# A change to a kernel

A Trainium2 kernel in raw Bass for eight cores. Each change is traced through the code before it is run; then its result is given, and at the end why.

## The inputs

From the reference program:

~~~python
D_MODEL = 2048
BATCH = 1
SEQ = 256
DEPTH = 1
CHUNK = 64
MEM_LEN = 256
Q_BLOCK = 128
TOKEN_BLOCK = 128
EPS = 1e-6
ROPE_THETA = 10000.0
A_WIDTH = D_MODEL // 2
A_HEADS = 8
A_HEAD_DIM = A_WIDTH // A_HEADS
IDX_HEADS = 16
IDX_DIM = 64
TOP_K_MAX = 256
POOL_WIDTH = D_MODEL // 4
POOL_WINDOWS = (2, 4, 8, 16)
POOL_GROUP = POOL_WIDTH // 4
M_WIDTH = D_MODEL // 4
M_HEADS = 4
M_HEAD_DIM = M_WIDTH // M_HEADS
IN_SPLITS = (A_WIDTH, A_WIDTH, A_WIDTH, IDX_HEADS * IDX_DIM, IDX_DIM, IDX_HEADS, POOL_WIDTH, M_WIDTH)
IN_WIDTH = 3 * A_WIDTH + IDX_HEADS * IDX_DIM + IDX_DIM + IDX_HEADS + POOL_WIDTH + M_WIDTH
MIX_WIDTH = A_WIDTH + POOL_WIDTH + M_WIDTH
PEER_HEADS = 8
N_KEYS = 128
N_EXPERTS = N_KEYS * N_KEYS
PEER_TOPK = 16
PEER_KEY_DIM = 256
kernel_name = 'hybrid_dsa_pool_mem_peer_block'
_drawn_inputs = setup_inputs
def setup_inputs(seed: int = 0) -> dict:
    key = jax.random.key(seed)
    ks = jax.random.split(key, 20)
    f32 = jnp.float32
    def nrm(k, shape, scale):
        return jax.random.normal(k, shape, f32) * scale
    def gain(k, shape):
        return 1.0 + 0.02 * jax.random.normal(k, shape, f32)
    L = DEPTH
    return {
        'x': jax.random.normal(ks[0], (BATCH, SEQ, D_MODEL), f32),
        'mem': jax.random.normal(ks[1], (BATCH, MEM_LEN, D_MODEL), f32),
        'attn_norm_gain': gain(ks[2], (L, D_MODEL)),
        'w_in': nrm(ks[3], (L, D_MODEL, IN_WIDTH), D_MODEL ** -0.5),
        'q_norm_gain': gain(ks[4], (L, A_HEAD_DIM)),
        'k_norm_gain': gain(ks[5], (L, A_HEAD_DIM)),
        'pool_w': nrm(ks[6], (L, len(POOL_WINDOWS), POOL_GROUP, POOL_GROUP), POOL_GROUP ** -0.5),
        'pool_scale': gain(ks[7], (L, POOL_WIDTH)),
        'mem_norm_gain': gain(ks[8], (L, D_MODEL)),
        'w_mem_kv': nrm(ks[9], (L, D_MODEL, 2 * M_WIDTH), D_MODEL ** -0.5),
        'mq_norm_gain': gain(ks[10], (L, M_HEAD_DIM)),
        'mk_norm_gain': gain(ks[11], (L, M_HEAD_DIM)),
        'w_out': nrm(ks[12], (L, MIX_WIDTH, D_MODEL), MIX_WIDTH ** -0.5),
        'ffn_norm_gain': gain(ks[13], (L, D_MODEL)),
        'peer_w_q': nrm(ks[14], (L, D_MODEL, PEER_HEADS * PEER_KEY_DIM), D_MODEL ** -0.5),
        'peer_sub_keys_1': nrm(ks[15], (L, N_KEYS, PEER_KEY_DIM // 2), (PEER_KEY_DIM // 2) ** -0.5),
        'peer_sub_keys_2': nrm(ks[16], (L, N_KEYS, PEER_KEY_DIM // 2), (PEER_KEY_DIM // 2) ** -0.5),
        'peer_u': nrm(ks[17], (L, N_EXPERTS, D_MODEL), D_MODEL ** -0.5),
        'peer_v': nrm(ks[18], (L, N_EXPERTS, D_MODEL), 0.5),
    }
def setup_inputs(seed=0):
    import zlib
    import numpy as np
    out = dict(_drawn_inputs(seed))
    spreads = {}
    factors = {'q_norm_gain': 14.053,
     'k_norm_gain': 11.666,
     'mem_norm_gain': 6.411,
     'mq_norm_gain': 6.713,
     'mk_norm_gain': 7.367,
     'pool_scale': 8.0,
     'ffn_norm_gain': 5.012}
    for name, (base, spread) in spreads.items():
        noise = np.random.default_rng([zlib.crc32(name.encode()), seed]).standard_normal(out[name].shape)
        drawn = base * np.exp(spread * noise) if base else spread * noise
        out[name] = jnp.asarray(drawn.astype(out[name].dtype))
    for name, factor in factors.items():
        out[name] = (out[name] * factor).astype(out[name].dtype)
    return out
~~~

## The kernel

This version passes the check below. Parts that the changes do not touch are left out, as marked.

~~~python
from contextlib import ExitStack
import concourse.bass as bass
from concourse import mybir
import numpy as np
F32 = mybir.dt.float32
F32R = mybir.dt.float32r
U32 = mybir.dt.uint32
ALU = mybir.AluOpType
ACT = mybir.ActivationFunctionType
AX_X = mybir.AxisListType.X
CORES = 8
P = 128
D = 2048
S = 256
T = S // CORES
J = P // T
SB = S // P
KT = D // P
C = D // J
HALF = C // 2
EPS = 1e-6
A_HEADS, M_HEADS, IDX_HEADS, DH = 8, 4, 16, 128
POOL_WINDOWS = (2, 4, 8, 16)
PEER_HEADS, N_KEYS, TOPK = 8, 128, 16
N_EXPERTS = N_KEYS * N_KEYS
GROUPS = PEER_HEADS // J
PICKS = GROUPS * TOPK
ENGINES, MOVED, ROOM = 16, 2, 3
SHARED = (8, 4)
NOWHERE = 65536.0
SEL_W = T + J * T
KI_W = 64 + IDX_HEADS
ATT_TOPK = 64
ATT_SCALE = 128.0 ** -0.5
IDX_SCALE = 64.0 ** -0.5
NOT_ADMISSIBLE = -1e38
TAKEN = -3e38
MASKED = -1e30
EARLY = [("gain_a", KT)]
SEL = [("sel", SEL_W)]
LATE = [("gain_m", KT), ("adm", S // 64), ("rope_k", SB * 2 * 64), ("rope_q", 2 * 64),
        ("iota", TOPK), ("pool_w", J * P), ("keys", 2 * N_KEYS), ("lower_engines", ENGINES + 1), ("pad_late", 11)]
SPREAD = [("head_gain", 4 * DH), ("pool_scale", P), ("resid", C), ("ident", P)]
WIDTH = dict(EARLY + SEL + LATE + SPREAD)
FIRST, N_EARLY, N_CONST = {}, 0, 0
for _name, _w in EARLY + SEL + LATE + SPREAD:
    FIRST[_name] = N_CONST
    N_CONST += _w
N_EARLY = FIRST["sel"]
N_LATE, N_SPREAD = FIRST["sel"] + SEL_W, FIRST["head_gain"]
UNITS = []
for _i in range(8):
    UNITS += [("k", _i), ("o1", 2 * _i), ("o1", 2 * _i + 1)]
UNITS += [("o2", _i) for _i in range(3)] + [("km", 0)] + [("o2", _i) for _i in range(3, 8)] + [("km", 1)]
UNITS += [("v", _i) for _i in range(8)]
UNITS += [("wo", _i) for _i in range(2)] + [("km", 2)] + [("wo", _i) for _i in range(2, 5)] + [("km", 3)] + [("wo", _i) for _i in range(5, 12)]
UNITS += [("vm", _i) for _i in range(4)] + [("wo", _i) for _i in range(12, KT)]
UNITS += [(f"wq{_g}", _i) for _g in range(GROUPS) for _i in range(8)]
N_WEIGHTS = len(UNITS)
UNITS += [(f"u{_g}", _i) for _g in range(GROUPS) for _i in range(TOPK)]
V1_TILES = [("v1", _i) for _i in range(MOVED, 10)] + [("moved", _i) for _i in range(ROOM)] + [("v1", _i) for _i in range(10, TOPK)]
UNITS += [("v0", _i) for _i in range(TOPK)] + V1_TILES
AT = {u: n for n, u in enumerate(UNITS)}
IS_U = [u[0] in ("u0", "u1") for u in UNITS]
PE_COUNT = [sum(not x for x in IS_U[:n + 1]) for n in range(len(UNITS))]
U_COUNT = [sum(IS_U[:n + 1]) for n in range(len(UNITS))]
UNIT = 2048
SLOTS = 10
EXTRA_BEFORE = {AT["km", 1]: ["ownT", "kz", "kT"], AT["v", 0]: ["x_rows0", "x_rows1"],
                AT["vm", 0]: ["mem_rows0", "mem_rows1"]}
EXTRA = [x for n in sorted(EXTRA_BEFORE) for x in EXTRA_BEFORE[n]]
SLOT_OF, FREED, LOADS = [], [], []
NOT_GATHERED = [SLOTS + EXTRA.index(x) for x in ("mem_rows0", "mem_rows1")]
def _assign_slots():
    free = [(i, None) for i in range(SLOTS)]
    done = 0
    for n in range(len(UNITS)):
        if n >= N_WEIGHTS:
            free = [x for x in free if x[0] not in NOT_GATHERED]
        while not free:
            free += [(SLOTS + EXTRA.index(x), x) for x in EXTRA_BEFORE.get(done, [])]
            if n < N_WEIGHTS or SLOT_OF[done] not in NOT_GATHERED:
                free.append((SLOT_OF[done], done))
            done += 1
        at, freed = free.pop(0)
        SLOT_OF.append(at)
        FREED.append(freed)
        LOADS.append(sum(SLOT_OF[m] == at for m in range(n + 1) if (m < N_WEIGHTS) == (n < N_WEIGHTS)))
_assign_slots()
def build(nc, a, out):
    with ExitStack() as ctx:
        def sb(name, shape, dt=F32):
            return ctx.enter_context(nc.sbuf_tensor(name, shape, dt))[tuple(slice(None) for _ in shape)]
        def sem(name):
            return ctx.enter_context(nc.semaphore(name))
        ring = sb("ring", [P, SLOTS, UNIT])
        x_rows = sb("x_rows", [P, SB, D])
        mem_rows = sb("mem_rows", [P, SB, D])
        with ExitStack() as split:
            def sb_split(name, shape):
                return split.enter_context(nc.sbuf_tensor(name, shape, F32R))[tuple(slice(None) for _ in shape)]
# ... lines 102 to 117 left out
        def const(name):
            return cst[:, FIRST[name]:FIRST[name] + WIDTH[name]]
# ... lines 120 to 127 left out
        keys = const("keys").rearrange("p (w n) -> p w n", w=2)
        iota, pool_scale, resid, lower_engines = const("iota"), const("pool_scale"), const("resid"), const("lower_engines")
        x_own, x_junk = x_rows[:, SB - 1, :], mem_rows[:, 0, :]
        mem_junk = tmp[:, :, :].rearrange("p a n -> p (a n)")
# ... lines 132 to 185 left out
        def routing(g):
            r = region_r[:, g, :]
            at = [0]
            def take(n):
                at[0] += n
                return r[:, at[0] - n:at[0]]
            return {
# ... lines 193 to 199 left out
                "ab_f": take(32).rearrange("p (w k) -> p w k", w=2),
                "sel": take(512).rearrange("p (w k m) -> p w k m", w=2, k=TOPK),
                "i12": take(32).rearrange("p (w k) -> p w k", w=2),
                "e": take(16).bitcast(U32), "g": take(16), "sum": take(1), "inv": take(1),
                "h": take(16), "act": take(16), "w": take(16),
            }
        routed = [routing(g) for g in range(GROUPS)]
        spread_w = [spare_b[:, 512 * (g + 1):512 * (g + 2)].rearrange("p (k t) -> p k t", k=TOPK) for g in range(GROUPS)]
        listed = mem_rows[:, :, :].rearrange("p b d -> p (b d)")
        numbers, place_of = kiz[:, :, :].rearrange("p b f -> p (b f)"), fold[:, 0:PICKS]
# ... lines 210 to 216 left out
        def cols(g):
            return slice(TOPK * (GROUPS - 1 - g), TOPK * (GROUPS - g))
        def shares(g):
            return slice(SHARED[0] * g, SHARED[0] * g + SHARED[g])
        qcs_flat, kidup_flat = qcs[:, :, :, :].rearrange("p n g f -> p (n g f)"), kidup[:, :, :].rearrange("p b f -> p (b f)")
        at_share = [qcs_flat[:, 128 * g:128 * g + SHARED[g] * TOPK].rearrange("p (s k) -> p s k", s=SHARED[g]) for g in range(GROUPS)]
        at_value = [kidup_flat[:, 128 * g:128 * g + SHARED[g] * TOPK].rearrange("p (s k) -> p s k", s=SHARED[g]) for g in range(GROUPS)]
        to_tile = [score[:, :].rearrange("p (s k) -> p s k", s=SHARED[0]),
                   kiT[:, 0:SHARED[1] * TOPK].rearrange("p (s k) -> p s k", s=SHARED[1])]
        to_row = [tmp[:, 0, :].rearrange("p (s r) -> p s r", s=SHARED[0]), tmp[:, 1, 0:SHARED[1] * P].rearrange("p (s r) -> p s r", s=SHARED[1])]
        to_token = [region_b[:, 1024 * i:1024 * (i + 1)] for i in range(2)]
        result = own1
        w_ki_flat = w_ki[:, :, :].rearrange("p k n -> p (k n)")
        to_place = w_ki_flat[:, 0:MOVED * ROOM * P].rearrange("p (m c r) -> p m c r", m=MOVED, c=ROOM)
        spread_moved = w_ki_flat[:, 768:768 + ROOM * T].rearrange("p (c t) -> p c t", c=ROOM)
        tiny = w_ki_flat[:, 864:]
        n_bounds = ENGINES + 1
        dropped, step_up, spare_rows, most, least = (tiny[:, i:i + 1] for i in range(5))
        excess, bounds, bounds_u = tiny[:, 16:16 + n_bounds], tiny[:, 40:40 + n_bounds], tiny[:, 64:64 + n_bounds].bitcast(U32)
        per_engine, even = tiny[:, 88:88 + ENGINES], tiny[:, 104:104 + n_bounds]
        is_below = tiny[:, 128:128 + MOVED * ENGINES].rearrange("p (m e) -> p m e", m=MOVED)
        bound_below = tiny[:, 160:160 + MOVED * ENGINES].rearrange("p (m e) -> p m e", m=MOVED)
        on_engine, first_of, nth, half, later_tile, in_tile, upper, target = (tiny[:, 192 + MOVED * i:192 + MOVED * (i + 1)] for i in range(8))
        tile_target = tiny[:, 208:208 + MOVED * ROOM].rearrange("p (m c) -> p m c", m=MOVED)
        moved_row, unfilled = tiny[:, 216:216 + MOVED], tiny[:, 220:220 + ROOM]
        half_row, half_at = tiny[:, 228:230].bitcast(U32), tiny[:, 232:234]
        moved_expert = tiny[:, 224:224 + ROOM].bitcast(U32)
        acc = ctx.enter_context(nc.psum_tensor("acc", [P, 4 * 512], F32))
        bank = [acc[:, i * 512:(i + 1) * 512] for i in range(4)]
        bank += [ctx.enter_context(nc.psum_tensor(f"bank{i}", [P, 512], F32))[:, :] for i in range(4, 8)]
# ... lines 247 to 282 left out
        gelu_done, act_ready = sem("gelu_done"), sem("act_ready")
        iotas_done, list_psum, list_evac, v_marked = (sem(x) for x in ("iotas_done", "list_psum", "list_evac", "v_marked"))
        to_token_ready, to_token_used, shared_psum = (sem(x) for x in ("to_token_ready", "to_token_used", "shared_psum"))
        balance_ready, balance_psum = sem("balance_ready"), sem("balance_psum")
        last_half_in, half_summed = sem("last_half_in"), sem("half_summed")
        result_done, out_done = sem("result_done"), sem("out_done")
        dve_step = sem("dve_step")
# ... lines 290 to 297 left out
        def slot(n):
            return place[SLOT_OF[n]]
        def slot_free(engine, n):
            m = FREED[n]
            if m in last_use:
                engine.wait_ge(*last_use[m])
            elif m is not None and IS_U[m]:
                engine.wait_ge(u_used, U_COUNT[m])
            elif m is not None:
                engine.wait_ge(pe_used, PE_COUNT[m])
        def unit_there(engine, n):
            filled = slot_in if n < N_WEIGHTS else gathered
            engine.wait_ge(filled[SLOT_OF[n]], 16 * LOADS[n])
        def quad(j):
            return slice(j * T, (j + 1) * T)
# ... lines 313 to 327 left out
                    sp.wait_ge(score_psum, 1)
                    sp.wait_ge(qm_ssq_done, 1)
                    sp.dma_start(late_rows[:, 0:C + P], a["gain_f"]).then_inc(rows_in, 16)
                if n in (5, 6):
                    b = n - 5
                    if b == 0:
                        sp.wait_ge(ssq_done, SB)
                    sp.dma_start(mem_rows[:, b, :], a["mem"][b * P:(b + 1) * P, :]).then_inc(mem_in[b], 16)
            sp.wait_ge(result_done, 2)
            sp.dma_start(out[:, HALF:C], result[:, HALF:C]).then_inc(out_done, 16)
            sp.wait_ge(out_done, 32)
        @block.gpsimd
        def _(pool):
            pool.iota(score[:, 0:P], [[1, P]], base=0, channel_multiplier=-1, allow_small_or_imprecise_dtypes=True).then_inc(iotas_done, 1)
            pool.wait_ge(h_done, 1)
            pool.iota(numbers, [[1, P]], base=0, channel_multiplier=0, allow_small_or_imprecise_dtypes=True)
            pool.iota(place_of, [[P, PICKS]], base=0, channel_multiplier=1, allow_small_or_imprecise_dtypes=True).then_inc(iotas_done, 1)
            for g in range(GROUPS):
                pool.wait_ge(experts_ready, g + 1)
                for k in range(TOPK):
                    n = AT[f"u{g}", k]
                    slot_free(pool, n)
                    pool.indirect_dma_start(
                        out=slot(n), out_offset=None, in_=a["u"],
                        in_offset=bass.IndirectOffsetOnAxis(ap=routed[g]["e"][:, k:k + 1], axis=0),
                    ).then_inc(gathered[SLOT_OF[n]], 16)
            def gather_v(n, row):
                slot_free(pool, n)
                pool.indirect_dma_start(
                    out=slot(n), out_offset=None, in_=a["v"],
                    in_offset=bass.IndirectOffsetOnAxis(ap=row, axis=0),
                    bounds_check=N_EXPERTS - 1, oob_is_err=False,
                ).then_inc(gathered[SLOT_OF[n]], 16)
            pool.wait_ge(v_marked, 1)
            for k in range(TOPK):
                at = cols(0).start + k
                gather_v(AT["v0", k], v_expert[:, at:at + 1])
            pool.wait_ge(v_marked, 2)
            for name, k in V1_TILES[:-1]:
                at = cols(1).start + k
                gather_v(AT[name, k], moved_expert[:, k:k + 1] if name == "moved" else v_expert[:, at:at + 1])
            n = AT[V1_TILES[-1]]
            slot_free(pool, n)
            for h in range(2):
                pool.indirect_dma_start(
                    out=slot(n)[:, h * D // 2:(h + 1) * D // 2], out_offset=None, in_=a["v"].rearrange("n (h d) -> (n h) d", h=2),
                    in_offset=bass.IndirectOffsetOnAxis(ap=half_row[:, h:h + 1], axis=0),
                    bounds_check=2 * N_EXPERTS - 1, oob_is_err=False,
                ).then_inc(last_half_in if h else gathered[SLOT_OF[n]], 16)
        @block.tensor
        def _(pe):
            mm, tr = nc.tensor.matmul, nc.tensor.transpose
            def used(ins):
                ins.then_inc(pe_used, 1)
            def transpose_x():
                for m in range(8):
                    b, k0 = m // 4, 4 * (m % 4)
                    if m % 4 == 0:
                        pe.wait_ge(x_in[b], 16)
                    if m >= 4:
                        pe.wait_ge(xt_evac, m - 3)
                    for i in range(4):
                        ins = tr(bank[4 + m % 4][:, i * P:(i + 1) * P], x_rows[:, b, (k0 + i) * P:(k0 + i + 1) * P], ident)
                    ins.then_inc(xt_psum, 1)
            def transpose_mem(batches):
                for m in batches:
                    b, k0 = m % 2, 4 * (m // 2)
                    if m < 2:
                        pe.wait_ge(mem_in[b], 16)
                    else:
                        pe.wait_ge(mt_evac, m - 1)
                    for i in range(4):
                        ins = tr(bank[6 + m % 2][:, i * P:(i + 1) * P], mem_rows[:, b, (k0 + i) * P:(k0 + i + 1) * P], ident)
                    ins.then_inc(mt_psum, 1)
            def keys_unit(i):
                for kt in (2 * i, 2 * i + 1):
                    pe.wait_ge(w_lo_done, kt + 1)
                    for b in range(SB):
                        rows = slice(b * P, (b + 1) * P)
                        for x, w in ((XT_hi, w_hi), (XT_hi, w_lo), (XT_lo, w_hi)):
                            for half in range(2):
                                ins = mm(bank[2 * b + half], x[:, kt, rows], w[:, kt % 2, half * 512:(half + 1) * 512],
                                         start=kt == 0 and x is XT_hi and w is w_hi, stop=kt == KT - 1 and x is XT_lo)
                    if kt % 2 == 0:
                        ins.then_inc(keys_used, 1)
                used(ins)
            def own1_unit(kt):
                n = AT["o1", kt]
                unit_there(pe, n)
                for j in range(J):
                    ins = mm(bank[4][quad(j), :], ownT[:, kt, 0:T], slot(n)[:, j * 512:(j + 1) * 512],
                             start=kt == 0, stop=kt == KT - 1)
                used(ins)
# ... lines 421 to 435 left out
            def mem_keys_unit(i):
                n = AT["km", i]
                if i == 0:
                    pe.wait_ge(k_evac, 4)
                    pe.wait_ge(mt_evac, 8)
                unit_there(pe, n)
                w = slot(n).rearrange("p (k n) -> p k n", k=4)
                for kk in range(4):
                    kt = 4 * i + kk
                    for b in range(SB):
                        ins = mm(bank[b], memT[:, kt, b * P:(b + 1) * P], w[:, kk, :], start=kt == 0, stop=kt == KT - 1)
                used(ins)
# ... lines 448 to 451 left out
            for j in range(J):
                ins = mm(bank[4][quad(j), :], sel[:, 0:T], x_own[:, j * C:(j + 1) * C], start=True, stop=True)
            ins.then_inc(own_psum, 1)
            keys_unit(0)
            pe.wait_ge(sel_done, 1)
            for m in range(6):
                if m >= 2:
                    pe.wait_ge(own_evac, m - 1)
                for i, k in enumerate(range(3 * m, min(3 * m + 3, KT))):
                    ins = mm(bank[6 + m % 2][:, i * SEL_W:(i + 1) * SEL_W], x_own[:, k * P:(k + 1) * P], sel_r, start=True, stop=True)
                ins.then_inc(own_psum, 1)
            pe.wait_ge(wki_lo_done, 1)
# ... lines 464 to 471 left out
            for i in range(1, 8):
# ... lines 473 to 475 left out
                if i == 1:
                    pe.wait_ge(ki_evac, 1)
                    for b in range(SB):
                        ins = mm(bank[5][:, S + b * 64:S + (b + 1) * 64], score[:, b * P:(b + 1) * P], fold, start=True, stop=True)
                    ins.then_inc(ki_psum, 1)
                    pe.wait_ge(rows_in, 32)
                    mm(bank[6], spread, head_gain_rows, start=True, stop=True)
                    mm(bank[7][:, 0:P], spread, pool_scale_rows, start=True, stop=True).then_inc(gains_psum, 1)
                if i == 2:
                    pe.wait_ge(ki_roped, 1)
# ... lines 486 to 508 left out
            for hh in range(2):
                for c in range(2):
                    ins = mm(bank[6 + hh][:, c * S:(c + 1) * S], qiT[64 * hh:64 * hh + 64, c, :], kiT[64 * hh:64 * hh + 64, :],
                             start=True, stop=True)
            ins.then_inc(idx_psum, 1)
            own2_unit(4)
# ... lines 515 to 534 left out
            for g in range(2):
                for j in range(J):
                    ins = mm(bank[6][quad(j), g * S:(g + 1) * S], qT[:, g, quad(j)], kT[:, 4 * g + j, :], start=True, stop=True)
            ins.then_inc(logit_psum, 1)
            for i in range(5, 8):
# ... lines 540 to 551 left out
            for m in range(8):
                if m == 1:
                    pe.wait_ge(own2T_evac, 2)
                    pe.wait_ge(late_in, 16)
                    for j in range(J):
                        ins = mm(bank[7][quad(j), 2 * P:3 * P], dT[:, quad(j)], pool_w[:, j, :], start=True, stop=True)
                    ins.then_inc(pool_psum, 1)
                    pe.wait_ge(mix_pool, 1)
# ... lines 560 to 567 left out
            def values_unit(i):
                n = AT["v", i]
                unit_there(pe, n)
                pe.wait_ge(ctx_evac, i + 1)
                w = slot(n).rearrange("p (k n) -> p k n", k=2)
                for kk in range(2):
                    kt = 2 * i + kk
                    for g in range(2):
                        for j in range(J):
                            ins = mm(bank[2 + g][quad(j), 0:P], ctxT[:, kt, g * P + j * T:g * P + (j + 1) * T],
                                     w[:, kk, (4 * g + j) * P:(4 * g + j + 1) * P], start=kt == 0, stop=kt == KT - 1)
                used(ins)
            for i in range(8):
                values_unit(i)
            def out_unit(kt):
                n = AT["wo", kt]
                unit_there(pe, n)
                for j in range(J):
                    ins = mm(bank[5][quad(j), :], mixT[:, kt, :], slot(n)[:, j * C:(j + 1) * C], start=kt == 0, stop=kt == KT - 1)
                used(ins)
# ... lines 588 to 607 left out
            for j in range(J):
                ins = mm(bank[6][quad(j), 0:S], qmT[:, quad(j)], kmT[:, j, :], start=True, stop=True)
            ins.then_inc(logit_psum, 1)
            for kt in range(10, 3 * J):
# ... lines 612 to 638 left out
            pe.wait_ge(ctxm_evac, 4)
            mm(bank[7], late_spread, gain_f_rows, start=True, stop=True).then_inc(gains_psum, 1)
            pe.wait_ge(mix_ready, 3)
            tr(bank[6][:, 0:P], mix[:, 3, :], ident).then_inc(mix_t, 1)
# ... lines 643 to 645 left out
            pe.wait_ge(h_ssq_done, 1)
            mm(bank[6][:, 0:1], tmask4[:, :, :].rearrange("p j t -> p (j t)"), h_ssq, start=True, stop=True).then_inc(h_sum, 1)
            pe.wait_ge(hn_done, 1)
            for c in range(J):
# ... lines 650 to 652 left out
            for g in range(GROUPS):
# ... lines 654 to 657 left out
                    for kk in range(2):
                        kt = 2 * i + kk
                        for j in range(J):
                            ins = mm(bank[4][quad(j), 0:2 * P] if g == 0 else bank[6][quad(j), 0:2 * P],
                                     hnT[:, kt % J, T * (kt // J):T * (kt // J + 1)],
                                     w[:, kk, j * 2 * P:(j + 1) * 2 * P], start=kt == 0, stop=kt == KT - 1)
                    used(ins)
                r = routed[g]
                pe.wait_ge(pq_evac, g + 1)
                for w in range(2):
                    ins = tr(bank[7][:, w * P:(w + 1) * P], r["qz"][:, w * P:(w + 1) * P], ident)
                ins.then_inc(pq_t, 1)
                pe.wait_ge(pqT_evac, g + 1)
                for w in range(2):
                    ins = mm(bank[7][:, 2 * P + w * P:2 * P + (w + 1) * P], r["qT"][:, w, :], keys[:, w, :], start=True, stop=True)
                ins.then_inc(pkey_psum, 1)
                if g == 0:
                    for j in range(J):
                        if j == 0:
                            pe.wait_ge(masks_done, 1)
                        ins = mm(bank[j], rep[:, j, :, :].rearrange("p r t -> p (r t)"), hn, start=True, stop=True)
                    ins.then_inc(hrep_psum, 1)
                if g + 1 < GROUPS:
                    pe.wait_ge(pkey_evac, g + 1)
            pe.wait_ge(experts_ready, GROUPS)
            for m in range(8):
                if m >= 3:
                    pe.wait_ge(list_evac, m - 2)
                for i in range(4):
                    at = 4 * m + i
                    ins = tr(bank[(4, 6, 7)[m % 3]][:, i * P:(i + 1) * P], expert[:, at:at + 1].to_broadcast([P, P]), ident)
                ins.then_inc(list_psum, 1)
            pe.wait_ge(list_evac, 8)
            for s in range(SHARED[0]):
                pe.wait_ge(to_token_ready, s + 1)
                mm(bank[4], to_row[0][:, s, :], to_token[s % 2][:, 512:1024], start=s == 0, stop=s == SHARED[0] - 1)
                mm(bank[6], to_row[0][:, s, :], to_token[s % 2][:, 0:512], start=s == 0, stop=False).then_inc(to_token_used, 1)
            pe.wait_ge(balance_ready, 1)
            mm(bank[7][:, 0:n_bounds], dropped.to_broadcast([P, P]), lower_engines, start=True, stop=True).then_inc(balance_psum, 1)
            pe.wait_ge(balance_ready, 2)
            for c in range(ROOM):
                for m in range(MOVED):
                    ins = mm(bank[7][:, 32 + c:33 + c], to_place[:, m, c, :], moved_row[:, m:m + 1], start=m == 0, stop=m == MOVED - 1)
            ins.then_inc(balance_psum, 1)
            sums = [bank[5], bank[4]]
            def tile_half(h, n, weights, last=False):
                for c in range(J):
                    at = h * D // 2 + c * HALF
                    ins = mm(sums[h][quad(c), 0:HALF], weights, slot(n)[:, at:at + HALF], start=False, stop=last)
                return ins
            def gathered_tile(n, weights):
                unit_there(pe, n)
                tile_half(0, n, weights)
                used(tile_half(1, n, weights))
            pe.wait_ge(act_ready, 1)
            for h in range(2):
                for c in range(J):
                    q = 2 * h + c // 2
                    mm(sums[h][quad(c), 0:HALF], ident[:, quad(q)], h_res[:, c % 2 * HALF:(c % 2 + 1) * HALF], start=True, stop=False)
            for k in range(TOPK):
                gathered_tile(AT["v0", k], spread_w[0][:, k, :])
                if k == 11:
                    for s in range(SHARED[1]):
                        pe.wait_ge(to_token_ready, SHARED[0] + s + 1)
                        ins = mm(bank[6], to_row[1][:, s, :], to_token[s // 2][:, s % 2 * 512:(s % 2 + 1) * 512],
                                 start=False, stop=s == SHARED[1] - 1)
                    ins.then_inc(shared_psum, 1)
            pe.wait_ge(act_ready, 2)
            for c in range(ROOM):
                for m in range(MOVED):
                    ins = mm(bank[7][:, 64 + c * T:64 + (c + 1) * T], to_place[:, m, c, :], spread_w[1][:, m, :], start=m == 0, stop=m == MOVED - 1)
            ins.then_inc(balance_psum, 1)
            pe.wait_ge(balance_ready, 3)
            for name, k in V1_TILES[:-1]:
                gathered_tile(AT[name, k], spread_moved[:, k, :] if name == "moved" else spread_w[1][:, k, :])
            name, k = V1_TILES[-1]
            n = AT[name, k]
            unit_there(pe, n)
            tile_half(0, n, spread_w[1][:, k, :], last=True).then_inc(half_summed, 1)
            pe.wait_ge(last_half_in, 16)
            tile_half(1, n, spread_w[1][:, k, :], last=True).then_inc(half_summed, 1)
        @block.scalar
        def _(act):
            def run(dst, src, function, **more):
                return nc.scalar.activation(dst, src, function, **more)
            def row_squares(rows, arrived, first, scratch):
                for b in range(SB):
                    act.wait_ge(arrived[b], 16)
                    if first + b:
                        act.wait_ge(ssq_done, first + b)
                    run(scratch, rows[:, b, :], ACT.Square, accum_out=ssq[:, first + b:first + b + 1]).then_inc(ssq_done, 1)
            def row_std(first):
                act.wait_ge(var_done, first // SB + 1)
                run(rstd[:, first:first + SB], var[:, first:first + SB], ACT.Sqrt).then_inc(std_done, 1)
            def split_keys_unit(i):
                n = AT["k", i]
                unit_there(act, n)
                for kk in range(2):
                    if i and kk == 0:
                        act.wait_ge(keys_used, i)
                    if i and kk == 1:
                        act.wait_ge(pe_used, PE_COUNT[AT["k", i - 1]])
                    run(w_hi[:, kk, :], slot(n)[:, kk * 1024:(kk + 1) * 1024], ACT.Copy).then_inc(w_hi_done, 1)
            def evac_mem(m):
                b, k0 = m % 2, 4 * (m // 2)
                act.wait_ge(mt_psum, m + 1)
                act.wait_ge(mt_evac, m)
                for i in range(4):
                    ins = run(memT[:, k0 + i, b * P:(b + 1) * P], bank[6 + m % 2][:, i * P:(i + 1) * P], ACT.Copy,
                              scale=gain_m[:, k0 + i:k0 + i + 1])
                ins.then_inc(mt_evac, 1)
            act.dma_start(cst[:, 0:N_EARLY], a["c_early"]).then_inc(const_in, 16)
# ... lines 770 to 854 left out
            def sums_evac(m):
                act.wait_ge(ctx_psum, m + 1)
                act.wait_ge(ctx_evac, m)
                for i in range(2):
                    k = 2 * m + i
                    ins = run(ctxT[:, k, :], bank[6 + m % 2][:, i * S:(i + 1) * S], ACT.Copy, scale=gain_a[:, k:k + 1])
                ins.then_inc(ctx_evac, 1)
# ... lines 862 to 923 left out
            for g in range(GROUPS):
                act.wait_ge(u_used, TOPK * (g + 1))
                run(routed[g]["act"], routed[g]["h"], ACT.Gelu).then_inc(gelu_done, 1)
            act.wait_ge(half_summed, 1)
# ... lines 928 to 931 left out
        def _(dve):
            steps = [0]
            tt, ts, stt, red = nc.vector.tensor_tensor, nc.vector.tensor_scalar, nc.vector.scalar_tensor_tensor, nc.vector.tensor_reduce
            def link(ins):
                steps[0] += 1
                ins.then_inc(dve_step, 1)
                dve.wait_ge(dve_step, steps[0])
            def variance(dst, sums, n):
                return ts(dst, sums, 1.0 / n, EPS, ALU.mult, ALU.add)
            def row_rstd(first):
                cols = slice(first, first + SB)
                dve.wait_ge(ssq_done, first + SB)
                variance(var[:, cols], ssq[:, cols], D).then_inc(var_done, 1)
                dve.wait_ge(std_done, first // SB + 1)
                nc.vector.reciprocal(rstd[:, cols], rstd[:, cols]).then_inc(rstd_done, 1)
                dve.wait_ge(rstd_done, first // SB + 1)
            def evac_mem(m):
                b, k0 = m % 2, 4 * (m // 2)
                dve.wait_ge(mt_psum, m + 1)
                if m:
                    dve.wait_ge(mt_evac, m)
                tt(memT[:, k0:k0 + 4, b * P:(b + 1) * P], bank[6 + m % 2].rearrange("p (k s) -> p k s", k=4),
                   gain_m[:, k0:k0 + 4].unsqueeze(2).to_broadcast([P, 4, P]), ALU.mult).then_inc(mt_evac, 1)
            def split_keys_unit(i):
                n = AT["k", i]
                for kk in range(2):
                    dve.wait_ge(w_hi_done, 2 * i + kk + 1)
                    tt(w_lo[:, kk, :], slot(n)[:, kk * 1024:(kk + 1) * 1024], w_hi[:, kk, :], ALU.subtract).then_inc(w_lo_done, 1)
            def rope(dst, z, cos, sin, heads, half, tA, tB):
                step_a = tt(tA, z, cos, ALU.mult)
                link(tt(tB, z, sin, ALU.mult))
                a3, b3, d3 = (v.rearrange("p (h g f) -> p h g f", g=2, f=half) for v in (tA_flat[0], tB_flat[0], dst))
                tt(d3[:, :, 0, :], a3[:, :, 0, :], b3[:, :, 1, :], ALU.subtract)
                return tt(d3[:, :, 1, :], a3[:, :, 1, :], b3[:, :, 0, :], ALU.add)
# ... lines 966 to 1085 left out
            def sums_evac(m):
                dve.wait_ge(ctx_psum, m + 1)
                if m:
                    dve.wait_ge(ctx_evac, m)
                tt(ctxT[:, 2 * m:2 * m + 2, :], bank[6 + m % 2].rearrange("p (k s) -> p k s", k=2),
                   gain_a[:, 2 * m:2 * m + 2].unsqueeze(2).to_broadcast([P, 2, S]), ALU.mult).then_inc(ctx_evac, 1)
# ... lines 1092 to 1126 left out
            def best_eight(lists, half):
                cols = slice(8 * half, 8 * half + 8)
                for values, best, where in lists:
                    ins = nc.vector.max(best[:, cols], values)
                link(ins)
                for values, best, where in lists:
                    ins = nc.vector.max_index(where[:, cols], best[:, cols], values)
                link(ins)
                if half == 0:
                    for values, best, where in lists:
                        ins = nc.vector.match_replace(values, best[:, cols], values, TAKEN)
                    link(ins)
            def route(g):
                r = routed[g]
                dve.wait_ge(pkey_evac, g + 1)
                lists = [(r["score"][:, w, :], r["best"][:, w, :], r["where"][:, w, :]) for w in range(2)]
                for half in range(2):
                    best_eight(lists, half)
                link(tt(r["cand"].rearrange("p (a c) -> p a c", a=TOPK), r["best"][:, 0, :].unsqueeze(2).to_broadcast([P, TOPK, TOPK]),
                        r["best"][:, 1, :].unsqueeze(1).to_broadcast([P, TOPK, TOPK]), ALU.add))
                nc.vector.tensor_copy(r["where_f"], r["where"])
                for half in range(2):
                    best_eight([(r["cand"], r["pick"], r["at"])], half)
                nc.vector.tensor_single_scalar(r["ab"][:, 0, :], r["at"], 4, ALU.logical_shift_right)
                link(nc.vector.tensor_single_scalar(r["ab"][:, 1, :], r["at"], 15, ALU.bitwise_and))
                link(nc.vector.tensor_copy(r["ab_f"], r["ab"]))
                link(tt(r["sel"].rearrange("p w k m -> p (w k) m"), r["ab_f"].rearrange("p w k -> p (w k)").unsqueeze(2).to_broadcast([P, 2 * TOPK, TOPK]),
                        iota.unsqueeze(1).to_broadcast([P, 2 * TOPK, TOPK]), ALU.is_equal))
                link(tt(r["sel"], r["sel"], r["where_f"].unsqueeze(2).to_broadcast([P, 2, TOPK, TOPK]), ALU.mult))
                link(red(r["i12"], r["sel"], AX_X, ALU.add))
                stt(expert[:, cols(g)], r["i12"][:, 0, :], float(N_KEYS), r["i12"][:, 1, :], ALU.mult, ALU.add)
                stt(r["e"], r["i12"][:, 0, :], float(N_KEYS), r["i12"][:, 1, :], ALU.mult, ALU.add).then_inc(experts_ready, 1)
                ts(r["g"], r["pick"], r["pick"][:, 0:1], None, ALU.subtract).then_inc(pick_shift, 1)
            def dots(g, first, end):
                for k in range(first, end):
                    n = AT[f"u{g}", k]
                    unit_there(dve, n)
                    stt(slot(n), slot(n), 1.0, acc[:, :], ALU.mult, ALU.mult, accum_out=routed[g]["h"][:, k:k + 1]).then_inc(u_used, 1)
            def find_last(g):
                for half in range(2):
                    at = slice(cols(g).start + 8 * half, cols(g).start + 8 * half + 8)
                    ins = nc.vector.max_index(found[:, at], expert[:, at], listed[:, 0:P * cols(g).stop])
                link(ins)
            def mark_shared():
# ... lines 1171 to 1178 left out
                for g in range(GROUPS):
                    ins = ts(skipped[:, cols(g)], rank[:, cols(g)], best_rank[:, 8 * g + SHARED[g] - 1:8 * g + SHARED[g]], None, ALU.is_ge)
                link(ins)
                stt(v_expert, skipped, NOWHERE, expert, ALU.mult, ALU.add).then_inc(v_marked, 1)
                ts(kept, skipped, -1.0, 1.0, ALU.mult, ALU.add)
                for g in range(GROUPS):
                    ins = tt(at_share[g], rank[:, cols(g)].unsqueeze(1).to_broadcast([P, SHARED[g], TOPK]),
                             best_rank[:, 8 * g:8 * g + SHARED[g]].unsqueeze(2).to_broadcast([P, SHARED[g], TOPK]), ALU.is_equal)
                link(ins)
                for g in range(GROUPS):
                    ins = tt(at_value[g], at_share[g], later[:, cols(g)].unsqueeze(1).to_broadcast([P, SHARED[g], TOPK]), ALU.mult)
                link(ins)
                for g in range(GROUPS):
# ... lines 1192 to 1198 left out
                for g in range(GROUPS):
                    n = to_tile[g].shape[2]
                    tt(to_tile[g], numbers[:, 0:n].unsqueeze(1).to_broadcast([P, SHARED[g], n]),
                       owner_tile[:, shares(g)].unsqueeze(2).to_broadcast([P, SHARED[g], n]), ALU.is_equal)
                    ins = tt(to_row[g], numbers.unsqueeze(1).to_broadcast([P, SHARED[g], P]),
                             owner_row[:, shares(g)].unsqueeze(2).to_broadcast([P, SHARED[g], P]), ALU.is_equal)
                link(ins)
            def weights(g):
                r = routed[g]
                dve.wait_ge(pick_exp, g + 1)
                link(nc.vector.reciprocal(r["inv"], r["sum"]))
                dve.wait_ge(gelu_done, g + 1)
                link(stt(r["w"], r["act"], r["inv"], r["g"], ALU.mult, ALU.mult))
                link(tt(at_value[g], at_share[g], r["w"].unsqueeze(1).to_broadcast([P, SHARED[g], TOPK]), ALU.mult))
                link(red(shared_w[:, shares(g)], at_value[g], AX_X, ALU.add))
                link(tt(r["w"], r["w"], kept[:, cols(g)], ALU.mult))
                tt(spread_w[g], tmask[:, :].unsqueeze(1).to_broadcast([P, TOPK, T]), r["w"].unsqueeze(2).to_broadcast([P, TOPK, T]), ALU.mult)
                link(tt(to_row[g], to_row[g], shared_w[:, shares(g)].unsqueeze(2).to_broadcast([P, SHARED[g], P]), ALU.mult))
            def spread_share(g, s):
                n = to_tile[g].shape[2]
                at = to_token[s % 2] if g == 0 else to_token[s // 2][:, s % 2 * 512:(s % 2 + 1) * 512]
                if g == 0 and s >= 2:
                    dve.wait_ge(to_token_used, s - 1)
                if g == 1 and s % 2 == 0:
                    dve.wait_ge(to_token_used, SHARED[0])
                tt(at.rearrange("p (k t) -> p k t", k=n), to_tile[g][:, s, :].unsqueeze(2).to_broadcast([P, n, T]),
                   tmask[:, :].unsqueeze(1).to_broadcast([P, n, T]), ALU.mult).then_inc(to_token_ready, 1)
            def add_shared(g):
                if g == 0:
                    dve.wait_ge(to_token_used, SHARED[0])
                else:
                    dve.wait_ge(shared_psum, 1)
                tt(spread_w[g], spread_w[g], bank[4 if g == 0 else 6].rearrange("p (k t) -> p k t", k=TOPK), ALU.add).then_inc(act_ready, 1)
            def count_dropped():
                unmoved = slice(cols(1).start + MOVED, cols(0).stop)
                link(red(dropped, skipped[:, unmoved], AX_X, ALU.add))
                ts(moved_row, skipped[:, 0:MOVED], NOWHERE, 1.0, ALU.mult, ALU.add)
                at = cols(1).start + V1_TILES[-1][1]
                for h in range(2):
                    link(ts(half_at[:, h:h + 1], skipped[:, at:at + 1], 2 * NOWHERE, float(h), ALU.mult, ALU.add))
                    link(stt(half_row[:, h:h + 1], expert[:, at:at + 1], 2.0, half_at[:, h:h + 1], ALU.mult, ALU.add))
                ts(even, numbers[:, 0:n_bounds], float(MOVED * P // ENGINES), None, ALU.mult).then_inc(balance_ready, 1)
            def place_moved():
                dve.wait_ge(balance_psum, 1)
                link(ts(step_up, bank[7][:, ENGINES:n_bounds], -1.0 / ENGINES, None, ALU.mult))
                link(stt(excess, numbers[:, 0:n_bounds], step_up, bank[7][:, 0:n_bounds], ALU.mult, ALU.add))
                link(tt(per_engine, excess[:, 1:n_bounds], excess[:, 0:ENGINES], ALU.subtract))
                red(most, per_engine, AX_X, ALU.max)
                link(red(least, per_engine, AX_X, ALU.min))
                ts(most, most, 1.0 / 7.5, 1.0, ALU.mult, ALU.max)
                link(ts(least, least, -1.0 / 15.0, None, ALU.mult))
                link(tt(spare_rows, most, least, ALU.max))
                link(nc.vector.reciprocal(spare_rows, spare_rows))
                link(stt(bounds_u, excess, spare_rows, even, ALU.mult, ALU.add))
                link(nc.vector.tensor_copy(bounds, bounds_u))
                number = place_of[:, 0:MOVED]
                link(tt(is_below, bounds[:, 1:n_bounds].unsqueeze(1).to_broadcast([P, MOVED, ENGINES]),
                        number.unsqueeze(2).to_broadcast([P, MOVED, ENGINES]), ALU.is_le))
                red(on_engine, is_below, AX_X, ALU.add)
                link(tt(bound_below, is_below, bounds[:, 1:n_bounds].unsqueeze(1).to_broadcast([P, MOVED, ENGINES]), ALU.mult))
                link(red(first_of, bound_below, AX_X, ALU.max))
                link(tt(nth, number, first_of, ALU.subtract))
                ts(half, on_engine, 7.5, 32.0, ALU.is_ge, ALU.mult)
                ts(later_tile, nth, 7.5, 8.0, ALU.is_ge, ALU.mult)
                link(ts(in_tile, nth, 15.5, 8.0, ALU.is_ge, ALU.mult))
                stt(target, on_engine, 4.0, half, ALU.mult, ALU.add)
                link(tt(later_tile, later_tile, in_tile, ALU.add))
                link(tt(in_tile, nth, later_tile, ALU.subtract))
                link(ts(upper, in_tile, 3.5, 28.0, ALU.is_ge, ALU.mult))
                link(tt(target, target, in_tile, ALU.add))
                link(tt(target, target, upper, ALU.add))
                link(stt(target, later_tile, float(P // 8), target, ALU.mult, ALU.add))
                for c in range(ROOM):
                    ins = ts(tile_target[:, :, c], target, -float(P * c), None, ALU.add)
                link(ins)
                tt(moved_row, moved_row, expert[:, 0:MOVED], ALU.add)
                tt(to_place.rearrange("p m c r -> p (m c) r"), numbers.unsqueeze(1).to_broadcast([P, MOVED * ROOM, P]),
                   tile_target.rearrange("p m c -> p (m c)").unsqueeze(2).to_broadcast([P, MOVED * ROOM, P]), ALU.is_equal).then_inc(balance_ready, 1)
            def name_moved():
                dve.wait_ge(balance_psum, 2)
                link(ts(unfilled, bank[7][:, 32:32 + ROOM], 0.5, NOWHERE, ALU.is_lt, ALU.mult))
                stt(moved_expert, bank[7][:, 32:32 + ROOM], -1.0, unfilled, ALU.add, ALU.add).then_inc(v_marked, 1)
            route(0)
            dve.wait_ge(hrep_psum, 1)
            dots(0, 0, 4)
            route(1)
            dots(0, 4, 8)
            dve.wait_ge(list_evac, 4)
            find_last(1)
            dots(0, 8, 10)
            dve.wait_ge(list_evac, 8)
            find_last(0)
            dots(0, 10, 12)
            mark_shared()
            dots(0, 12, TOPK)
            weights(0)
            for s in range(SHARED[0]):
                spread_share(0, s)
                dots(1, s, s + 1)
            add_shared(0)
            count_dropped()
            dots(1, SHARED[0], SHARED[0] + 1)
            place_moved()
            dots(1, SHARED[0] + 1, SHARED[0] + 2)
            name_moved()
            dots(1, SHARED[0] + 2, TOPK)
            weights(1)
            for s in range(SHARED[1]):
                spread_share(1, s)
            add_shared(1)
            dve.wait_ge(balance_psum, 3)
            nc.vector.tensor_copy(spread_moved.rearrange("p c t -> p (c t)"), bank[7][:, 64:64 + ROOM * T]).then_inc(balance_ready, 1)
            dve.wait_ge(half_summed, 2)
            dve.wait_ge(result_done, 1)
            nc.vector.tensor_copy(result[:, HALF:C], bank[4][:, 0:HALF]).then_inc(result_done, 1)
def constants():
    pos = np.arange(S, dtype=np.float32)
    def rope(half):
        inv = (np.float32(10000.0) ** (-np.arange(half, dtype=np.float32) / np.float32(half))).astype(np.float32)
        ang = (pos[:, None] * inv[None, :]).astype(np.float32)
        return np.stack([np.cos(ang), np.sin(ang)], axis=1).astype(np.float32)
    pool = np.zeros((J, S, S), np.float32)
    for g, w in enumerate(POOL_WINDOWS):
        for t in range(S):
            lo = max(t + 1 - w, 0)
            pool[g, lo:t + 1, t] = np.float32(1.0) / np.float32(t + 1 - lo)
            pool[g, t, t] -= 1.0
    eye = np.eye(S, dtype=np.float32)
    rope_a = rope(64)
    row = np.arange(P)
    engine = 8 * (row >> 6) + ((row >> 2) & 7)
    def by_rows(x):
        return x.reshape(SB, P, -1).transpose(1, 0, 2).reshape(P, -1)
    cores = []
    for c in range(CORES):
        order = np.argsort(np.arange(S) // 64 <= c * T // 64, kind="stable")
        own = slice(c * T, (c + 1) * T)
        sel = np.concatenate([eye[:, own]] + [pool[g][:, own] for g in range(J)], axis=1)[order]
        sel = sel[(SB - 1) * P:]
        adm = np.where(order[::64] // 64 <= c * T // 64, 0.0, NOT_ADMISSIBLE).astype(np.float32)
        cores.append({
            "sel": sel, "adm": np.tile(adm, (P, 1)),
            "rope_k": by_rows(rope_a[order]), "order": order, "rope_q": np.tile(rope_a[own].reshape(T, -1), (J, 1)),
            "pad_late": np.zeros((P, 11), np.float32),
            "lower_engines": (engine[:, None] < np.arange(ENGINES + 1)[None, :]).astype(np.float32),
            "iota": np.tile(np.arange(TOPK, dtype=np.float32), (P, 1)),
        })
    return cores
def weight_units(w_in, w_mem, w_out, w_q):
    q, k, v, qi, ki, wi, pu, qm = np.split(w_in, np.cumsum([1024, 1024, 1024, 1024, 64, 16, 512])[:7], axis=1)
    def tiles(w):
        return w.reshape(KT, P, -1)
    def blocks(w, n):
        return tiles(w).reshape(KT, P, J, n)
# ... lines 1353 to 1355 left out
    def pack(t):
        n = UNIT // t.shape[2]
        return t.reshape(KT // n, n, P, -1).transpose(0, 2, 1, 3).reshape(KT // n, P, UNIT)
# ... lines 1359 to 1362 left out
def kernel(**inputs):
# ... lines 1364 to 1368 left out
    def by_k(g):
        return g.reshape(KT, P).T
    spread = np.repeat(np.eye(J, dtype=np.float32), T, axis=1)
    rows_of = {
        "head_gain": np.tile(np.concatenate([x[g][0] for g in ("q_norm_gain", "k_norm_gain", "mq_norm_gain", "mk_norm_gain")]), (J, 1)),
# ... lines 1374 to 1393 left out
    aps = {n: nc.dram_tensor(f"in_{n}", v.shape, F32, kind="ExternalInput").ap() for n, v in maps[0].items()}
    out = nc.dram_tensor("out_h", (P, C), F32, kind="ExternalOutput").ap()
# ... lines 1396 to 1400 left out
~~~

## The check

Each version is built for the chip and then run in the instruction-level simulator with its race detector on. The run must end, and the outputs must be finite and agree with the reference within bounds. A version can fail by a data race, a semaphore race, a deadlock, NaN or inf, wrong values, a read of memory that it has not written, or a refusal by the build. The simulator fills memory that was never written with NaN and refuses most reads of bytes that still belong to an earlier tile. The race detector takes semaphore waits and drains, with what follows from them, as order. Queue order serves between TensorE's matmuls and transposes, except in the row-tile case below; on another engine it does not order a compute instruction's write after an earlier compute instruction's read, whatever the distance. It also counts as data races, when nothing orders them, two engines on one PSUM bank and 32-partition quadrant, reads included; two matmuls from different row tiles of one tiling mode into one bank and quadrant; and two Pool instructions in which different Q7 cores both read or both write the same 16 partitions, the cores being counted from each operand's start partition. A wait on an engine's compute instruction covers its earlier compute instructions. Most reads of SBUF or PSUM bytes last written under another tensor's name are refused, padding included.

## Change 1, to the kernel above

~~~diff
--- before.py
+++ after.py
@@ -58,6 +58,7 @@
 UNITS += [(f"wq{_g}", _i) for _g in range(GROUPS) for _i in range(8)]
 N_WEIGHTS = len(UNITS)
 UNITS += [(f"u{_g}", _i) for _g in range(GROUPS) for _i in range(TOPK)]
+PLACED_AT = 3
 V1_TILES = [("v1", _i) for _i in range(MOVED, 10)] + [("moved", _i) for _i in range(ROOM)] + [("v1", _i) for _i in range(10, TOPK)]
 UNITS += [("v0", _i) for _i in range(TOPK)] + V1_TILES
 AT = {u: n for n, u in enumerate(UNITS)}
@@ -362,8 +363,9 @@
             for k in range(TOPK):
                 at = cols(0).start + k
                 gather_v(AT["v0", k], v_expert[:, at:at + 1])
-            pool.wait_ge(v_marked, 2)
             for name, k in V1_TILES[:-1]:
+                if (name, k) == ("moved", 0):
+                    pool.wait_ge(v_marked, 2)
                 at = cols(1).start + k
                 gather_v(AT[name, k], moved_expert[:, k:k + 1] if name == "moved" else v_expert[:, at:at + 1])
             n = AT[V1_TILES[-1]]
@@ -692,13 +694,6 @@
                 pe.wait_ge(to_token_ready, s + 1)
                 mm(bank[4], to_row[0][:, s, :], to_token[s % 2][:, 512:1024], start=s == 0, stop=s == SHARED[0] - 1)
                 mm(bank[6], to_row[0][:, s, :], to_token[s % 2][:, 0:512], start=s == 0, stop=False).then_inc(to_token_used, 1)
-            pe.wait_ge(balance_ready, 1)
-            mm(bank[7][:, 0:n_bounds], dropped.to_broadcast([P, P]), lower_engines, start=True, stop=True).then_inc(balance_psum, 1)
-            pe.wait_ge(balance_ready, 2)
-            for c in range(ROOM):
-                for m in range(MOVED):
-                    ins = mm(bank[7][:, 32 + c:33 + c], to_place[:, m, c, :], moved_row[:, m:m + 1], start=m == 0, stop=m == MOVED - 1)
-            ins.then_inc(balance_psum, 1)
             sums = [bank[5], bank[4]]
             def tile_half(h, n, weights, last=False):
                 for c in range(J):
@@ -722,13 +717,22 @@
                         ins = mm(bank[6], to_row[1][:, s, :], to_token[s // 2][:, s % 2 * 512:(s % 2 + 1) * 512],
                                  start=False, stop=s == SHARED[1] - 1)
                     ins.then_inc(shared_psum, 1)
+                    pe.wait_ge(balance_ready, 1)
+                    mm(bank[7][:, 0:n_bounds], dropped.to_broadcast([P, P]), lower_engines, start=True, stop=True).then_inc(balance_psum, 1)
             pe.wait_ge(act_ready, 2)
-            for c in range(ROOM):
-                for m in range(MOVED):
-                    ins = mm(bank[7][:, 64 + c * T:64 + (c + 1) * T], to_place[:, m, c, :], spread_w[1][:, m, :], start=m == 0, stop=m == MOVED - 1)
-            ins.then_inc(balance_psum, 1)
-            pe.wait_ge(balance_ready, 3)
             for name, k in V1_TILES[:-1]:
+                if (name, k) == V1_TILES[PLACED_AT]:
+                    pe.wait_ge(balance_ready, 2)
+                    for c in range(ROOM):
+                        for m in range(MOVED):
+                            ins = mm(bank[7][:, 32 + c:33 + c], to_place[:, m, c, :], moved_row[:, m:m + 1], start=m == 0, stop=m == MOVED - 1)
+                    ins.then_inc(balance_psum, 1)
+                    for c in range(ROOM):
+                        for m in range(MOVED):
+                            ins = mm(bank[7][:, 64 + c * T:64 + (c + 1) * T], to_place[:, m, c, :], spread_w[1][:, m, :], start=m == 0, stop=m == MOVED - 1)
+                    ins.then_inc(balance_psum, 1)
+                if (name, k) == ("moved", 0):
+                    pe.wait_ge(balance_ready, 3)
                 gathered_tile(AT[name, k], spread_moved[:, k, :] if name == "moved" else spread_w[1][:, k, :])
             name, k = V1_TILES[-1]
             n = AT[name, k]
@@ -1296,16 +1300,14 @@
                 spread_share(0, s)
                 dots(1, s, s + 1)
             add_shared(0)
+            dots(1, SHARED[0], TOPK)
             count_dropped()
-            dots(1, SHARED[0], SHARED[0] + 1)
-            place_moved()
-            dots(1, SHARED[0] + 1, SHARED[0] + 2)
-            name_moved()
-            dots(1, SHARED[0] + 2, TOPK)
             weights(1)
             for s in range(SHARED[1]):
                 spread_share(1, s)
             add_shared(1)
+            place_moved()
+            name_moved()
             dve.wait_ge(balance_psum, 3)
             nc.vector.tensor_copy(spread_moved.rearrange("p c t -> p (c t)"), bank[7][:, 64:64 + ROOM * T]).then_inc(balance_ready, 1)
             dve.wait_ge(half_summed, 2)
~~~

### Trace

1. Hunks in order.
 - Hunk 1 adds `PLACED_AT = 3`; `V1_TILES` is unchanged: v1 2..9, moved 0..2, v1 10..15.
 - Hunk 2 (Pool) moves `pool.wait_ge(v_marked, 2)` to just before the gather of ("moved", 0).
 - Hunk 3 (PE) removes the two placing blocks after the `to_row[0]` loop: bank 7 columns 0:17 and 32:35, with waits on `balance_ready` 1 and 2 and two `balance_psum` increments.
 - Hunk 4 (PE) puts the column 0:17 matmul at k == 11 of v0, and puts the column 32:35 group and the column 64:160 group at `V1_TILES[3]`. The `balance_ready` 3 wait goes before ("moved", 0).
 - Hunk 5 (DVE) runs `dots(1, 8, 16)` in one go, then `count_dropped`, `weights(1)`, the shares and `add_shared(1)`, then `place_moved` and `name_moved`.

2. Hunk 1: does index 3 land before the moved tiles? `V1_TILES[3]` is ("v1", 5), and ("moved", 0) is index 8. The placing block therefore comes five tiles ahead of the first moved tile in PE order. `UNITS` keeps its content, so slots and counts do not move.

3. Hunk 2: does an early v1 gather read something unwritten? It reads `v_expert[:, at:at + 1]`, all written by the one `stt(v_expert, ...)` that increments `v_marked` to 1, and Pool has waited for 1. `moved_expert` is written in `name_moved`, whose last instruction takes `v_marked` to 2. The wait for 2 stands ahead of the moved gathers. The final gather reads `half_row`, written in `count_dropped`, earlier on DVE than that increment and linked, and Pool reaches it after the same wait. The reads are ordered.

4. Waiting cycle: can PE, DVE and Pool block each other? A walk with values follows.
 - DVE: `add_shared(0)` waits for `to_token_used` 8, which PE supplies after `to_token_ready` 8. No balance wait now stands between, so PE goes on to `act_ready` 1.
 - DVE runs `dots(1, 8, 16)`, needing only u1 gathers, which Pool issues before any v gather. `count_dropped` then brings `balance_ready` to 1.
 - `weights(1)` waits for `gelu_done` 2, which needs `u_used` 32; all 32 dots precede it.
 - `spread_share(1, s)` brings `to_token_ready` to 12. PE reaches k == 11 of v0 and waits for 9..12, then increments `shared_psum`, then finds `balance_ready` at 1 and increments `balance_psum` to 1.
 - `add_shared(1)` sees `shared_psum` 1 and brings `act_ready` to 2. `place_moved` sees `balance_psum` 1 and ends with `balance_ready` 2.
 - PE passes `act_ready` 2, consumes v1 2, 3, 4, whose gathers stand ahead of Pool's new wait, then sees `balance_ready` 2 and brings `balance_psum` to 2 and then 3.
 - DVE's `name_moved` sees 2 and sets `v_marked` 2, freeing Pool. DVE then sees 3 and brings `balance_ready` to 3. PE passes the wait at ("moved", 0).
 No cycle appears. The slot waits ahead of v1 2, 3, 4 are on tiles used earlier in `UNITS` order, and PE takes those tiles in that order.

5. Bank 7, columns 0:17: who else touches the bank around the new position? Earlier uses are the list transposes with m % 3 == 2, and PE waited for `list_evac` 8 before this. DVE reads columns 0:17 in `place_moved` after `balance_psum` 1, and PE next writes bank 7 only behind `pe.wait_ge(balance_ready, 2)`. The last instruction of `place_moved`, `tt(to_place...)`, carries that increment and comes after its bank 7 reads, so the wait covers them. This pair is closed in both directions.

6. Bank 7, columns 32:35 and then 64:160: what separates the read of the first group from the writing of the second? PE runs

 `ins = mm(bank[7][:, 32 + c:33 + c], ...)` six times, `ins.then_inc(balance_psum, 1)` (value 2), and directly after it `ins = mm(bank[7][:, 64 + c * T:64 + (c + 1) * T], ...)` six times, then `ins.then_inc(balance_psum, 1)` (value 3).

 There is no wait between the two groups. DVE runs `dve.wait_ge(balance_psum, 2)`, then `ts(unfilled, bank[7][:, 32:32 + ROOM], ...)`, a link, and `stt(moved_expert, bank[7][:, 32:32 + ROOM], ...)`. From value 2 on, DVE may read bank 7 while PE writes columns 64:160 of bank 7.

7. Could the disjoint columns save it? The operand `to_place[:, m, c, :]` has 128 columns, so each output covers all 128 partitions and hence all four quadrants. The Trainium skill's page on PSUM says a TensorE write and a VectorE read of one bank and one 32-partition quadrant collide even at disjoint columns, without any arbitration, so the guard must be by bank and quadrant. The check counts the same pair as a data race.

8. Could another wait order the second group after the DVE reads? Before the change, PE waited for `act_ready` 2 between the groups, and `add_shared(1)`, which gives it, followed `name_moved` on DVE. Now `add_shared(1)` precedes both `place_moved` and `name_moved`, and PE passes its `act_ready` 2 wait before `V1_TILES[0]`, so it says nothing about the reads. `balance_ready` 2 comes from `place_moved`, also earlier than the reads. `balance_ready` 3 is the first DVE signal after them, and PE waits for it only at index 8, five tiles after the write. `v_marked` 2 goes to Pool, and through Pool PE could learn of it only from the moved tiles on. In the other direction, DVE waits for 3 only after `name_moved`. Neither order is enforced.

9. Correctness of the data in the second group: it reads `spread_w[1][:, m, :]` after `act_ready` 2, and `to_place` after `balance_ready` 2. Its start flags clear only status bits, so the finished columns 32:35 keep their numbers. The `tensor_copy` to `spread_moved` waits for 3. The fault is one of access timing, not of arithmetic.

10. Remaining places. `weights(1)` and the shares use `kiT`, `tmp`, `kidup` and `region_b` views, while `count_dropped` and `place_moved` write `tiny` and `to_place` inside `w_ki`, plus reads of `numbers` and `fold`; the new order brings no overlap in the printed lines. `moved_row` is scaled in `count_dropped` and completed in `place_moved` before `balance_ready` 2, so PE reads the finished values. While DVE reads bank 6 in `add_shared(1)`, PE's v0 and v1 tiles write banks 4 and 5 and its new matmuls write bank 7. `balance_psum` is incremented by PE alone in order, so its waits are met unambiguously.

11. Weighing: the semaphore walk finishes, the values come out right and the operands are the ones used before. One fault stands: the DVE reads of bank 7 in `name_moved` against the second PE group into the same bank and all four quadrants, with no order in the code. It needs no left-out line, and the two instructions that collide are adjacent in time on any schedule. The forecast is a PSUM bank conflict reported as a data race.

Verdict before the run: it fails with a data race (chance of passing: 4 in 100).

### Result

The version failed with a data race.

~~~text
PsumBankConflict: PSUM bank conflict (core 0): DVE READ(bank7) and the earlier PE WRITE(bank7) both use PSUM bank 7, partitions 0-31, and nothing orders them: the earlier instruction is PE instruction #1357 and engine DVE is only synchronized with PE instructions through #1351.
Prior Instruction I-2078 :  PE Matmult out=[dt.float32@bank7_set+128:[[512, 128], [1, 32]]] in=[dt.float32@region_b_set+3104:[[4096, 128], [1, 32]], dt.float32@w_ki_set+640:[[1280, 128], [1, 128]]] start_tensor_calc=False stop_tensor_calc=True tile_size=(128, 128) tile_position=(0, 0)  update:S[balance_psum]++1
Current Instruction I-3121 : DVE TensorScalarPtr wait:S[balance_psum]>=2 out=[dt.float32@w_ki_set+1084:[[1280, 128], [1, 3]]] in=[dt.float32@bank7_set+32:[[512, 128], [1, 3]], 0.5, 65536] op0=AluOpType.is_lt reverse0=False op1=AluOpType.mult reverse1=False apply_transpose=False is_tensor_scalar_addr=False is_scalar_tensor_tensor=False is_tensor_tensor_scan=False negate_second_output=False  update:S[dve_step]++1
~~~

## Trying a fix

Steps 6 and 8 found this. PE #1357 ends the group in columns 64:160. DVE's I-3121, `ts(unfilled, ...)`, is synchronized only through #1351, which gave `balance_psum` 2. PE needs a wait signalled after both `name_moved` reads; `v_marked` 2 supplies it.

~~~diff
--- before.py
+++ after.py
@@ -728,4 +728,5 @@
                             ins = mm(bank[7][:, 32 + c:33 + c], to_place[:, m, c, :], moved_row[:, m:m + 1], start=m == 0, stop=m == MOVED - 1)
                     ins.then_inc(balance_psum, 1)
+                    pe.wait_ge(v_marked, 2)
                     for c in range(ROOM):
                         for m in range(MOVED):
~~~

`stt(moved_expert, ...)` makes the second `v_marked` increment after the linked `ts(unfilled, ...)`, so both bank 7 reads precede the second group. A new cycle is the risk, but `name_moved` needs only `balance_psum` 2, already given by the first group, and no later tile. Counts and space stay unchanged. A fault hidden by the early stop, perhaps in left-out lines, remains possible but unlikely. Chance of passing: 93 in 100.

The patched version passed the check.

The run confirms that the wait closes the conflict and creates no deadlock; the patched version was not run on a chip. "PE needs a wait" is too strong: `name_moved` could wait for `balance_psum` 3 instead, since PE reaches 3 without it. The patch cures the fault. It also ends the overlap of `name_moved` with the tiles v1 5 to 9, which PE now holds back too and which write banks 4 and 5 only.

## Why change 1 failed

The rule that decides the case is in the Trainium skill's PSUM page: a TensorE write and a VectorE read of one bank and quadrant collide even at disjoint columns. That page reports error 1004 and wrong read data, so a chip run that overlaps them is harmed too (not run). Before the change, `pe.wait_ge(act_ready, 2)` separated the groups, and `add_shared(1)` followed `name_moved` on DVE.

The trace in hindsight. The forecast before the run was right, and for the real cause. Steps 6 and 7 and step 8's finding that neither order is enforced decided it, and they hold.

Step 8 is false in "`balance_ready` 3 is the first DVE signal after them": the second read, `stt(moved_expert, ...)`, itself raises `v_marked` to 2, before `balance_ready` 3. PE did not wait for `v_marked` in this version, so the missing order stands, and the patch uses that signal.

Step 10 is false in "While DVE reads bank 6 in `add_shared(1)`, PE's v0 and v1 tiles write banks 4 and 5": v1 tiles sit behind `pe.wait_ge(act_ready, 2)`, which `add_shared(1)` itself releases, so of the tiles only those of v0 can overlap it. The same sentence goes on "and its new matmuls write bank 7", which is too wide: only the column 0:17 matmul at k == 11 can overlap that read, because both groups at `V1_TILES[3]` sit behind the same wait.

Step 11 goes too far in "adjacent in time on any schedule": nothing fixes when DVE reads, and it may do so after the second group has ended. The missing order alone makes the race.

The patched version, which differs only in one added PE wait, supports step 4's finding of no cycle in the simulator. Step 10's check of views rests on printed lines only, with parts left out.

To carry over. When matmul groups that share a PSUM bank are brought together on PE, check that the reader's semaphore value covers the last group into that bank and quadrant, or that PE waits for the reads between the groups, and look for a wait that the move has made ineffective.
